# A change to a kernel

A Trainium2 kernel in Tile. Each change is traced through the code before it is run; then its result is given, and at the end why.

## The inputs

From the reference program:

~~~python
D_MODEL = 1024
BATCH = 1
SEQ = 256
DEPTH = 2
BLOCK_Q = 128
EPS = 1e-6
MLA_HEADS = 6
MLA_Q_LORA = 384
MLA_KV_LORA = 256
MLA_NOPE = 64
MLA_ROPE = 32
MLA_V = 64
ROPE_THETA = 10000.0
DSA_HEADS = 5
DSA_DIM = 64
IDX_HEADS = 8
IDX_DIM = 64
DSA_TOPK = 256
SB_HEADS = 5
SB_DIM = 64
REL_BUCKETS = 32
REL_MAX_DIST = 128
D_FF = -(-8 * D_MODEL // (3 * 256)) * 256
PLE_DIM = 256
MIX_WIDTH = MLA_HEADS * MLA_V + DSA_HEADS * DSA_DIM + SB_HEADS * SB_DIM
IN_SPLITS = (MLA_Q_LORA, MLA_KV_LORA, MLA_ROPE,
             DSA_HEADS * DSA_DIM, DSA_DIM, DSA_DIM,
             IDX_HEADS * IDX_DIM, IDX_DIM, IDX_HEADS,
             SB_HEADS * SB_DIM, SB_HEADS * SB_DIM, SB_HEADS * SB_DIM)
D_IN = sum(IN_SPLITS)
N_A = DEPTH // 2
N_B = DEPTH - N_A
HEAD_DIM = 64
MIX_WIDTH_2 = D_MODEL
MEM_HEADS = 4
MEM_WIDTH = MEM_HEADS * HEAD_DIM
MEM_LEN = 256
CONV_CH = MIX_WIDTH_2 - MEM_WIDTH
CONV_K = 3
NSA_HEADS = CONV_CH // HEAD_DIM
NSA_KV_GROUPS = 2
N_BRANCH = 3
CMP_LEN = 32
def setup_inputs(seed=0):
    out = dict(first_inputs(seed))
    for name, value in second_inputs(seed + 1).items():
        if name != "x":
            out[name + "_2"] = value
    return out
def setup_inputs(seed=0):
    import zlib
    import numpy as np
    out = dict(_drawn_inputs(seed))
    spreads = {}
    factors = {'mla_q_norm': 4.439,
     'mla_kv_norm': 2.727,
     'ple_norm': 2.896,
     'b_q_gain_2': 7.959,
     'kv_norm_2': 3.014,
     'k_gain_2': 7.137,
     'cmp_pos_2': 3.652,
     'mem_norm_2': 7.323,
     'mem_q_gain_2': 8.0,
     'mem_k_gain_2': 8.0}
    for name, (base, spread) in spreads.items():
        noise = np.random.default_rng([zlib.crc32(name.encode()), seed]).standard_normal(out[name].shape)
        drawn = base * np.exp(spread * noise) if base else spread * noise
        out[name] = __import__('jax').numpy.asarray(drawn.astype(out[name].dtype))
    for name, factor in factors.items():
        out[name] = (out[name] * factor).astype(out[name].dtype)
    return out
~~~

## The kernel

This version passes the check below. Parts that the changes do not touch are left out, as marked.

~~~python
import math
from contextlib import ExitStack
import numpy as np
import concourse.bass as bass
import concourse.tile as tile
from concourse import mybir
from concourse._compat import with_exitstack
F32 = mybir.dt.float32
F32R = mybir.dt.float32r
AF = mybir.ActivationFunctionType
OP = mybir.AluOpType
AX = mybir.AxisListType
S = 256
EPS = 1e-6
NEG = -1e30
CHUNK = 2048
def rng(*spans):
    return np.concatenate([np.arange(a, b) for a, b in spans])
def fm_chunks(kt, mt):
    out = []
    pairs = max(1, CHUNK // (kt * 256))
    if kt * 256 <= CHUNK:
# ... lines 23 to 34 left out
def tm_chunks(kt, n):
    g = max(1, CHUNK // n)
    return [(k, min(g, kt - k)) for k in range(0, kt, g)]
def pack_fm(w, cols=None):
    if cols is not None:
        w = w[:, cols]
    kt, mt = w.shape[0] // 128, w.shape[1] // 128
    parts = []
    for m, nm, k, nk in fm_chunks(kt, mt):
        b = w[k * 128:(k + nk) * 128, m * 128:(m + nm) * 128]
        parts.append(b.reshape(nk, 128, nm * 128).transpose(1, 0, 2).reshape(-1))
    return np.concatenate(parts)
def pack_tm(w, cols=None):
    if cols is not None:
        w = w[:, cols]
    kt, n = w.shape[0] // 128, w.shape[1]
    parts = []
    for k, nk in tm_chunks(kt, n):
        b = w[k * 128:(k + nk) * 128]
        parts.append(b.reshape(nk, 128, n).transpose(1, 0, 2).reshape(-1))
    return np.concatenate(parts)
def cols_of(v, n):
    return np.ascontiguousarray(v.reshape(n, 128).T)
O_CQ, O_CKV, O_KR, O_DQ, O_DK, O_DV, O_IQ, O_IK, O_IW, O_SQ, O_SK, O_SV = (
    0, 384, 640, 672, 992, 1056, 1120, 1632, 1696, 1704, 2024, 2344)
def win_cols():
    h = lambda o, i, n=1: (o + 64 * i, o + 64 * (i + n))
    krs = ((O_KR + 16, O_KR + 32), (O_KR, O_KR + 16))
    spans = [
        h(O_IK, 0), h(O_IK, 0), h(O_IQ, 0, 8),
        (O_CQ, O_CQ + 384), (O_CKV, O_CKV + 256),
        h(O_SK, 4), (O_KR, O_KR + 32), *krs,
        h(O_SQ, 4), h(O_DQ, 4),
        h(O_SK, 0, 2), h(O_SQ, 0, 2), h(O_SK, 2, 2), h(O_SQ, 2, 2),
        h(O_DQ, 0, 4), h(O_DK, 0), h(O_DK, 0),
    ]
    return rng(*spans)
def uq_cols():
    out = []
    for h in range(6):
        o = 96 * h
        nope = [(o, o + 64)]
        rope = [(o + 64, o + 96), (o + 80, o + 96), (o + 64, o + 80)]
        out += nope + rope if h % 2 == 0 else rope + nope
    return rng(*out)
MIX_ROWS = rng((0, 384), (384, 640), (640, 704), (960, 1024), (704, 960))
def nsa_pairs(base=0):
    return rng(*[s for i in range(6) for s in ((base + 64 * i, base + 64 * i + 64),
                                              (base + 64 * (6 + i), base + 64 * (6 + i) + 64))])
def bucket(d, mx):
    f = np.maximum(d, 1).astype(np.float32)
    big = 16 + (np.log(f / np.float32(16)) / np.float32(math.log(mx / 16)) * np.float32(16)).astype(np.int32)
    return np.where(d < 16, d, np.minimum(big, 31))
class Consts:
    def __init__(self):
        self.at, self.parts, self.n = {}, [], 0
    def add(self, name, a):
        a = np.asarray(a, np.float32)
        full = np.zeros((128, a.shape[1]), np.float32)
        full[:a.shape[0]] = a
        self.at[name] = (self.n, a.shape[1])
        self.parts.append(full)
        self.n += a.shape[1]
    def array(self):
        return np.concatenate(self.parts, axis=1)
# ... lines 100 to 118 left out
def hot_tables():
    c = Consts()
    d = np.maximum(255 - np.arange(384), 0)
    c.add("hot1", bucket(d, 128)[None, :] == np.arange(32)[:, None])
    c.add("hot2", bucket(d, 1024)[None, :] == np.arange(32)[:, None])
    return c
# ... lines 125 to 141 left out
CT = const_tables()
HT = hot_tables()
NT = nsa_tables()
class Gains:
    def __init__(self):
        self.at, self.parts, self.n = {}, [], 0
    def add(self, name, a):
        self.at[name] = (self.n, a.shape[1])
        self.parts.append(a)
        self.n += a.shape[1]
# ... lines 152 to 200 left out
def host_arrays(I):
    A = {}
# ... lines 203 to 247 left out
class Net:
    def __init__(self, ctx, tc, A):
        self.tc, self.nc, self.A = tc, tc.nc, A
        self.specs = specs()
        pool = lambda name, bufs=1, **kw: ctx.enter_context(tc.tile_pool(name=name, bufs=bufs, **kw))
        P = bass.MemoryType.PSUM
        self.keep = pool("keep")
        self.wp = pool("wp", 3)
        self.xp = pool("xp")
        self.tmp = pool("tmp", 2)
        self.dram = pool("dram", space=bass.MemoryType.DRAM)
        self.pacc = pool("pacc", 2, space=P)
        self.ps = pool("ps", 3, space=P)
        self.pt = pool("pt", 2, space=P)
        self.po = pool("po", 1, space=P)
    def consts(self):
        nc, k = self.nc, self.keep
        self.h = k.tile([128, 8, S], F32, name="h")
        nc.sync.dma_start(self.h, self.A["xt"])
        g = self.gains_at
        self.gt = k.tile([128, self.ng], F32, name="gt")
        nc.scalar.dma_start(self.gt, self.A["gains"])
        self.c = k.tile([128, CT.n], F32, name="cst")
# ... lines 271 to 274 left out
        r = k.tile([128, 4, 128], F32R, name="cr")
# ... lines 276 to 280 left out
        o = k.tile([128, 2, 128], F32, name="ones")
# ... lines 282 to 284 left out
        e = k.tile([128, 2], F32, name="eps")
# ... lines 286 to 288 left out
    def gain(self, name, j=0, n=1):
        a = self.gains_at[name][0]
        return self.gt[:, a + j:a + j + n]
    def chunk(self, spec, off, n):
        nc = self.nc
        src = self.A[spec]
        st = self.wp.tile([128, CHUNK], F32, tag="ws", name="ws", bufs=2)
        nc.sync.dma_start(st[:, :n], bass.AP(tensor=src.tensor, offset=src.offset + off, ap=[[n, 128], [1, n]]))
        H = self.wp.tile([128, CHUNK], F32R, tag="wh", name="wh")
        L = self.wp.tile([128, CHUNK], F32R, tag="wl", name="wl")
        nc.scalar.copy(H[:, :n], st[:, :n])
        nc.vector.tensor_tensor(L[:, :n], st[:, :n], H[:, :n], op=OP.subtract)
        return H, L
    def fm(self, spec, x, evac, N=S):
        nc = self.nc
        _, kt, cols = self.specs[spec]
        mt = cols // 128
        xH, xL = x
        off, acc = 0, {}
        for m0, nm, k0, nk in fm_chunks(kt, mt):
            n = nk * nm * 128
            H, L = self.chunk(spec, off, n)
            off += 128 * n
            for m in range(m0, m0 + nm, 2):
                w = min(2, m0 + nm - m)
                if k0 == 0:
                    acc[m] = self.pacc.tile([128, 2, S], F32, tag="acc", name="acc")
                for k in range(nk):
                    for j in range(w):
                        a = k * nm * 128 + (m - m0 + j) * 128
                        for p, (wt, xt) in enumerate(((H, xH), (H, xL), (L, xH))):
                            nc.tensor.matmul(acc[m][:, j, :N], wt[:, a:a + 128], xt[:, k0 + k, :N],
                                             start=(k0 + k == 0 and j == 0 and p == 0),
                                             stop=(k0 + k == kt - 1 and p == 2), skip_group_check=True)
                if k0 + nk == kt:
                    evac(m, w, acc.pop(m)[:, :w, :N])
    def tm(self, spec, x, evac):
        nc = self.nc
        _, kt, cols = self.specs[spec]
        xH, xL = x
        off = 0
        acc = [self.pacc.tile([128, 512], F32, tag="acc", name="acc") for _ in range(2)]
        for k0, nk in tm_chunks(kt, cols):
            n = nk * cols
            H, L = self.chunk(spec, off, n)
            off += 128 * n
            for k in range(nk):
                for b in range(2):
                    for p, (wt, xt) in enumerate(((H, xH), (H, xL), (L, xH))):
                        nc.tensor.matmul(acc[b][:, :cols], xt[:, k0 + k, b * 128:(b + 1) * 128],
                                         wt[:, k * cols:(k + 1) * cols], start=(k0 + k == 0 and p == 0),
                                         stop=(k0 + k == kt - 1 and p == 2))
        for b in range(2):
            evac(b, acc[b][:, :cols])
    def xpair(self, kt, tag="x", pool=None):
        pool = pool or self.xp
        return (pool.tile([128, kt, S], F32R, tag=tag + "H", name=tag + "H"),
                pool.tile([128, kt, S], F32R, tag=tag + "L", name=tag + "L"))
    def split(self, x, sl, src, gain=None):
        nc = self.nc
        H, L = x[0][:, sl], x[1][:, sl]
        if gain is None:
            nc.scalar.copy(H, src)
            nc.vector.tensor_tensor(L, src, H, op=OP.subtract)
        else:
            nc.scalar.activation(H, src, AF.Copy, scale=gain)
            nc.vector.scalar_tensor_tensor(L, src, gain, H, op0=OP.mult, op1=OP.subtract)
    def log_exp(self):
        self.tc.keep_in_program_order(self.nc.scalar.preload_act_table_set("natural_log_exp_and_others"))
    def rsqrt(self, out, src, scale, eps=None):
        nc = self.nc
        self.log_exp()
        nc.scalar.activation(out, src, AF.Ln, bias=(eps if eps is not None else self.eps)[:src.shape[0]], scale=scale)
        nc.scalar.activation(out, out, AF.Exp, scale=-0.5)
    def bank(self, pool=None, tag="s"):
        pool = pool or self.ps
        return pool.tile([128, 512], F32, tag=tag, name="bk")
    def squares(self, src, acc, first):
        nc = self.nc
        if first:
            nc.gpsimd.tensor_tensor(acc, src, src, op=OP.mult)
        else:
            q = self.tmp.tile([128, 2, S], F32, tag="sq", name="sq", bufs=1)
            nc.gpsimd.tensor_tensor(q, src, src, op=OP.mult)
            nc.gpsimd.tensor_tensor(acc, acc, q, op=OP.add)
    def rstd_of(self, acc, n, name, tokens=False):
        nc = self.nc
        bk = self.bank()
        for j in range(2):
            nc.tensor.matmul(bk[:, :S], self.ones, acc[:, j], start=(j == 0), stop=(j == 1))
        rs = self.keep.tile([128, S], F32, tag="rs", name=name, bufs=2)
        self.rsqrt(rs, bk[:, :S], 1.0 / n)
        if not tokens:
            return rs
        bt = self.bank()
        for b in range(2):
            for j in range(2):
                nc.tensor.matmul(bt[:, 2 * b:2 * b + 2], acc[:, j, b * 128:(b + 1) * 128], self.ones[:, :2],
                                 start=(j == 0), stop=(j == 1))
        rt = self.keep.tile([128, 4], F32, tag="rt", name=name + "t", bufs=2)
        self.rsqrt(rt, bt[:, :4], 1.0 / n)
        return rs, rt
    def start_norm(self, *gains):
        self.nacc = self.tmp.tile([128, 2, S], F32, tag="nacc", name="nacc", bufs=1)
        self.nx = [(self.xpair(8, t), g) for g, t in gains]
        return [x for x, _ in self.nx]
    def norm_pair(self, j):
        for x, g in self.nx:
            for k in (2 * j, 2 * j + 1):
                self.split(x, k, self.h[:, k], self.gain(g, k))
        self.squares(self.h[:, 2 * j:2 * j + 2], self.nacc, j == 0)
    def add_h(self, m, w, ps):
        nc = self.nc
        assert w == 2
        nc.vector.tensor_tensor(self.h[:, m:m + 2], self.h[:, m:m + 2], ps, op=OP.add)
        self.norm_pair(m // 2)
    def bc(self, rs, n):
        return rs[:, None, :].to_broadcast([128, n, S])
    def head_norm(self, out, src, gain, eighth=False):
        nc = self.nc
        n, N = src.shape[1], src.shape[2]
        q = self.tmp.tile([128, 2, S], F32, tag="hn", name="hn")[:, :n, :N]
        nc.scalar.activation(q, src, AF.Square)
        bk = self.bank().rearrange("p (a s) -> p a s", a=2)[:, :n, :N]
        for j in range(n):
            nc.tensor.matmul(bk[:, j], self.bd, q[:, j], start=True, stop=True)
        if eighth:
            self.rsqrt(q, bk, 1.0, self.eps64)
        else:
            self.rsqrt(q, bk, 1.0 / 64)
        nc.vector.scalar_tensor_tensor(out, src, gain, q, op0=OP.mult, op1=OP.mult)
    def row_heads(self, pool, heads, score, values, out, scale=1.0, causal=True, gates=None, first=True, last=True):
        nc = self.nc
        wid = (128, 256) if causal else (256, 256)
        W = S + wid[0]
        off = (S, 0)
        q0 = (0, S - wid[0])
        for h in heads:
            mx = pool.tile([128, 2], F32, tag="mx", name="mx", bufs=4)
            sm = pool.tile([128, 2], F32, tag="sm", name="sm", bufs=4)
            bk = self.bank()
            pw = pool.tile([128, W], F32, tag="pw", name="pw", bufs=4)
            pT = pool.tile([128, W], F32, tag="pT", name="pT", bufs=4)
            for qb in (1, 0):
                score(h, qb, bk[:, off[qb]:off[qb] + wid[qb]])
            if causal:
                for qb in (1, 0):
                    nc.vector.tensor_reduce(mx[:, qb:qb + 1], bk[:, off[qb]:off[qb] + wid[qb]], axis=AX.X, op=OP.max,
                                            negate=True)
            else:
                nc.vector.tensor_reduce(mx[:, ::-1], bk.rearrange("p (a s) -> p a s", a=2), axis=AX.X, op=OP.max,
                                        negate=True)
            if scale != 1.0:
                nc.vector.tensor_scalar(mx, mx, scale, None, op0=OP.mult)
            for qb in (1, 0):
                nc.scalar.activation(pw[:, off[qb]:off[qb] + wid[qb]], bk[:, off[qb]:off[qb] + wid[qb]], AF.Exp,
                                     bias=mx[:, qb:qb + 1], scale=scale, accum_out=sm[:, qb:qb + 1])
            nc.vector.reciprocal(sm, sm)
            for qb in (1, 0):
                r = pw[:, off[qb]:off[qb] + wid[qb]]
                if gates is not None:
                    nc.vector.tensor_scalar(r, r, sm[:, qb:qb + 1], gates(h, qb), op0=OP.mult, op1=OP.mult)
                else:
                    nc.vector.tensor_scalar(r, r, sm[:, qb:qb + 1], None, op0=OP.mult)
            bt = self.bank(self.pt, "t")
            for kb in (0, 1):
                for qb in range(2):
                    if wid[qb] > 128 * kb:
                        a = S * kb + qb * 128 - q0[kb]
                        nc.tensor.transpose(bt[:, a:a + 128], pw[:, off[qb] + kb * 128:off[qb] + kb * 128 + 128],
                                            self.ident)
            self.flip = not self.flip
            (nc.scalar.copy if self.flip else nc.vector.tensor_copy)(pT, bt[:, :W])
            for kb in (0, 1):
                nc.tensor.matmul(out(h)[:, q0[kb]:], values(h, kb), pT[:, S * kb:S * kb + S - q0[kb]],
                                 start=(first and kb == 0), stop=(last and kb == 1), skip_group_check=True)
    flip = False
    def bias_tiles(self, pool, hot, rel, nh):
        nc = self.nc
        rt = pool.tile([32, nh], F32, name="rel")
        nc.scalar.dma_start(rt, self.A[rel])
        bk = self.bank()
        nc.tensor.matmul(bk[:nh, :384], rt, hot, start=True, stop=True)
        vec = pool.tile([16, 384], F32, name="vec")
        nc.vector.tensor_copy(vec[:nh], bk[:nh, :384])
        d = self.dram.tile([nh, 384], F32, name="toep" + rel)
        nc.scalar.dma_start(d, vec[:nh])
        return d
    def load_bias(self, pool, tag, d, nh):
        nc = self.nc
        bH = pool.tile([128, nh, S], F32R, tag=tag + "H", name="bH")
        bL = pool.tile([128, nh, S], F32R, tag=tag + "L", name="bL")
        for a in range(0, nh, 2):
            n = min(2, nh - a)
            st = self.tmp.tile([128, 2, S], F32, tag="gu", name="bst", bufs=3)
            nc.scalar.dma_start(st[:, :n], bass.AP(tensor=d.tensor, offset=d.offset + a * 384,
                                                   ap=[[1, 128], [384, n], [1, S]]))
            nc.scalar.copy(bH[:, a:a + n], st[:, :n])
            nc.vector.tensor_tensor(bL[:, a:a + n], st[:, :n], bH[:, a:a + n], op=OP.subtract)
        return bH, bL
    def add_bits(self, out, bits, stop=True):
        self.nc.tensor.matmul(out, self.negI, bits, start=False, stop=stop, skip_group_check=True)
    def attention1(self, i, x):
        nc, acc = self.nc, self.nacc
        with ExitStack() as ctx:
            pool = ctx.enter_context(self.tc.tile_pool(name=f"at{i}", bufs=1))
            mix = self.xpair(8, "m", pool)
            rs, rt = self.rstd_of(acc, 1024, "rs", tokens=True)
            tile_ = lambda n, name, dt=F32: pool.tile([128, n, S], dt, name=name)
            ikq = tile_(5, "ikq")
            cqr, ckr = self.xpair(3, "cq", pool), self.xpair(2, "ck", pool)
            csq = pool.tile([128, 5, S], F32, tag="q6", name="csq")
            yx = tile_(2, "yx")
            sk, sq, dq, dk = tile_(2, "sk"), tile_(2, "sq"), tile_(2, "dq"), tile_(1, "dk")
            rs2 = pool.tile([128, S], F32, name="rs2")
            nc.gpsimd.tensor_tensor(rs2, rs, rs, op=OP.mult)
            def scaled(out, ps, f=None):
                if f is None:
                    nc.vector.tensor_tensor(out, ps, self.bc(rs, ps.shape[1]), op=OP.mult)
                else:
                    nc.vector.scalar_tensor_tensor(out, ps, f, self.bc(rs, ps.shape[1]), op0=OP.mult, op1=OP.mult)
            def lora(j, ps):
                x_, k, name = (cqr, j, "cq") if j < 3 else (ckr, j - 3, "ckv")
                self.split(x_, k, ps, self.gain(f"{name}{i}", k))
                nc.scalar.activation(csq[:, j], ps, AF.Square)
            def evac_in(m, w, ps):
                if m < 4:
# ... lines 516 to 535 left out
            vt = pool.tile([128, 2, 384], F32, name="vt")
            iw = pool.tile([128, 2, 8], F32, name="iw")
            def evac_tm(b, ps):
                nc.vector.tensor_scalar(iw[:, b], ps[:, :8], rt[:, 2 * b:2 * b + 1], 0.125 * 8 ** -0.5,
                                        op0=OP.mult, op1=OP.mult)
                nc.scalar.activation(vt[:, b], ps[:, 8:], AF.Copy, scale=rt[:, 2 * b:2 * b + 1])
            self.fm(f"win{i}", x, evac_in)
            self.tm(f"wtm{i}", x, evac_tm)
# ... lines 544 to 551 left out
            def score(h, qb, out):
                n = 128 * (qb + 1)
                r = 64 if h == 4 else 64 * (h % 2)
                nc.tensor.matmul(out, dqh(h)[:, qb * 128:qb * 128 + 128], dk[r:r + 64, 0, :n], start=True, stop=False,
                                 skip_group_check=True)
                for b in (bH, bL):
                    nc.tensor.matmul(out, self.revR, b[:, h, 256 - n:], start=False, stop=False,
                                     skip_group_check=True)
                self.add_bits(out, drop[:, qb, :n])
            for hs, slot in (((0, 1), 3), ((2, 3), 4), ((4,), 5)):
                o = self.po.tile([128, S], F32, tag="o", name="o")
# ... lines 563 to 570 left out
    def after_lora(self, i, pool, rs, rs2, rt, csq, cqr, ckr, ikq):
# ... lines 572 to 576 left out
        r = pool.tile([128, 2, S], F32, name="rlr")
# ... lines 578 to 581 left out
        self.tabq = pool.tile([128, 2, S], F32, name="tabq")
# ... lines 583 to 590 left out
        t = pool.tile([128, 4], F32, name="rkt")
# ... lines 592 to 596 left out
    def top_keys(self, pool, ikq, iw):
        nc = self.nc
        isc = pool.tile([128, 2, S], F32, name="isc")
        drop = pool.tile([128, 2, S], F32R, name="drop")
        full = pool.tile([128, S], F32, name="cfull")
        nc.gpsimd.memset(full[:, :128], 0.0)
        nc.gpsimd.tensor_copy(full[:, 128:], self.cc("cbits"))
        for qb in (1, 0):
            n = 128 * (qb + 1)
            for g in ((0, 2), (1, 3), (4, 6), (5, 7)):
# ... lines 607 to 611 left out
                rl = self.tmp.tile([128, 2, S], F32, tag="gu", name="rl", bufs=3)[:, :, :n]
# ... lines 613 to 621 left out
            for r in range(8):
                m8 = pool.tile([128, 8], F32, tag="m8", name="m8", bufs=2)
                nc.vector.max(out=m8, in_=v)
                nc.vector.match_replace(out=v, in_to_replace=m8, in_values=v, imm_value=-3e38)
            nc.vector.scalar_tensor_tensor(drop[:, qb, :n], v, -2e38, full[:, 256 - n:], op0=OP.is_gt, op1=OP.max)
        return drop
    def low_rank(self, i, pool, mix, cqr, ckr, yx):
        nc = self.nc
        q6 = pool.tile([128, 6, S], F32, tag="q6", name="q6")
        k6 = pool.tile([128, 6, S], F32, name="k6")
        v6 = pool.tile([128, 2, 384], F32, name="v6")
        kt = pool.tile([128, S], F32, name="krt")
# ... lines 634 to 640 left out
        def evac_q(m, w, ps):
            nc.vector.tensor_tensor(q6[:, m:m + w], ps, self.tabq, op=OP.mult)
        def evac_k(m, w, ps):
            for a in range(2):
                r = 64 * a
                o = k6[r:r + 64, 2 * m + a:2 * (m + w):2]
                nc.vector.tensor_tensor(o, ps[r:r + 64], self.rkv[r:r + 64, None, :].to_broadcast([64, w, S]),
                                        op=OP.mult)
        def evac_v(b, ps):
            nc.scalar.activation(v6[:, b], ps, AF.Copy, scale=self.rkvt[:, 2 * b:2 * b + 1])
        self.fm(f"uq{i}", cqr, evac_q)
        self.fm(f"uk{i}", ckr, evac_k)
        self.tm(f"uv{i}", ckr, evac_v)
        def score(h, qb, out):
            nc.tensor.matmul(out, q6[:, h, qb * 128:qb * 128 + 128], k6[:, h, :128 * (qb + 1)], start=True,
                             stop=False, skip_group_check=True)
            self.add_bits(out[:, 128 * qb:], self.cbits)
        for p in range(3):
            o = self.po.tile([128, S], F32, tag="o", name="o")
            self.row_heads(pool, (2 * p, 2 * p + 1), score, lambda h, kb: v6[:, kb, 64 * h:64 * h + 64],
                           lambda h: o[64 * (h % 2):64 * (h % 2) + 64], scale=96 ** -0.5)
            nc.scalar.copy(mix[0][:, p], o)
            nc.vector.tensor_tensor(mix[1][:, p], o, mix[0][:, p], op=OP.subtract)
    def stick(self, pool, hs, kk, qq, values, mix, slot, base):
        nc = self.nc
        n = len(hs)
        q0 = (0, 128)
        W = S + 128
        wts = []
        for h in hs:
            z = self.bank()[:, :W]
            sp = pool.tile([128, W], F32, tag="pw", name="sp", bufs=4)
            wt = pool.tile([128, W], F32, tag="pT", name="wt", bufs=4)
            for kb in range(2):
                nc.tensor.matmul(z[:, S * kb:S * kb + S - q0[kb]], kk(h)[:, kb * 128:(kb + 1) * 128],
                                 qq(h)[:, q0[kb]:], start=(kb == 0), stop=False, skip_group_check=True)
                self.add_bits(z[:, S * kb:S * kb + 128], self.sbits)
            self.log_exp()
            nc.scalar.activation(sp, z, AF.Abs)
            nc.scalar.activation(sp, sp, AF.Exp, scale=-1.0)
            nc.scalar.activation(sp, sp, AF.Ln, bias=1.0)
            nc.vector.scalar_tensor_tensor(sp, z, 0.0, sp, op0=OP.max, op1=OP.add)
            nc.tensor.matmul(z[:, 128:S], self.nones, sp[:, S:], start=False, stop=False, skip_group_check=True)
            nc.tensor.matmul(z, self.ntri, sp, start=False, stop=True, skip_group_check=True)
            nc.scalar.activation(wt, z, AF.Exp)
            wts.append(wt)
        o = self.po.tile([128, S], F32, tag="o", name="o")
        for a, h in enumerate(hs):
            r = base + 64 * a
            for kb in range(2):
                nc.tensor.matmul(o[r:r + 64, q0[kb]:], values(h, kb), wts[a][:, S * kb:S * kb + S - q0[kb]], start=(kb == 0),
                                 stop=(kb == 1), skip_group_check=True)
        r, e = base, base + 64 * n
        nc.scalar.copy(mix[0][r:e, slot], o[r:e])
        nc.vector.tensor_tensor(mix[1][r:e, slot], o[r:e], mix[0][r:e, slot], op=OP.subtract)
    def ple_in(self, i):
        nc = self.nc
        x = self.xpair(2, "p", self.xp)
        pt = self.tmp.tile([128, 2, S], F32, tag="sq", name="pin", bufs=1)
        nc.scalar.dma_start(pt, self.A["pt"][:, i])
        self.split(x, slice(0, 2), pt)
        pp = self.keep.tile([128, 8, S], F32, tag="pp", name="pp")
        def evac(m, w, ps):
            nc.scalar.copy(pp[:, m:m + w], ps)
        self.fm(f"pp{i}", x, evac)
        return pp
    def ffn1(self, i, x):
        nc, acc = self.nc, self.nacc
        with ExitStack() as ctx:
            pool = ctx.enter_context(self.tc.tile_pool(name=f"ff{i}", bufs=1))
            f = self.xpair(22, "f", pool)
            rs = self.rstd_of(acc, 1024, "rs")
            def evac(m, w, ps):
                t = self.tmp.tile([128, 2, S], F32, tag="gu", name="gu", bufs=3)
                nc.vector.tensor_tensor(t, ps, self.bc(rs, 2), op=OP.mult)
                nc.scalar.activation(t[:, 0], t[:, 0], AF.Silu)
                nc.vector.tensor_tensor(t[:, 0], t[:, 0], t[:, 1], op=OP.mult)
                self.split(f, m // 2, t[:, 0])
            self.fm(f"gu{i}", x, evac)
            nx = self.start_norm((f"ple{i}", "x"))
            self.fm(f"dn{i}", f, self.add_h)
        return nx[0]
    def ple1(self, i, x, pp, nxt):
        nc, acc = self.nc, self.nacc
        rs = self.rstd_of(acc, 1024, "rs")
        nx = self.start_norm(*nxt)
        def evac(m, w, ps):
            t = self.tmp.tile([128, 2, S], F32, tag="gu", name="gu", bufs=3)
            nc.vector.tensor_tensor(t, ps, self.bc(rs, 2), op=OP.mult)
            nc.scalar.activation(t, t, AF.Sigmoid)
            nc.vector.tensor_tensor(t, t, pp[:, m:m + w], op=OP.mult)
            self.add_h(m, w, t)
        self.fm(f"pg{i}", x, evac)
        return nx
    def memory(self):
        nc = self.nc
        with ExitStack() as ctx:
            pool = ctx.enter_context(self.tc.tile_pool(name="mem", bufs=1))
            x = self.xpair(8, "x", pool)
            acc = pool.tile([128, 2, S], F32, name="macc")
            mm = self.keep.tile([128, 8, S], F32, tag="pp", name="mm")
            self.mk, self.mv = (mm[:, 0:2], mm[:, 4:6]), (mm[:, 2:4], mm[:, 6:8])
            for j in range(4):
                m = self.tmp.tile([128, 2, S], F32, tag="gu", name="min", bufs=3)
                nc.scalar.dma_start(m, self.A["memt"][:, 2 * j:2 * j + 2])
                for a in range(2):
                    self.split(x, 2 * j + a, m[:, a], self.gain("mem", 2 * j + a))
                self.squares(m, acc, j == 0)
            rs, rt = self.rstd_of(acc, 1024, "rm", tokens=True)
            for i in range(2):
                k, v = self.mk[i], self.mv[i]
                def evac_k(m, w, ps):
                    nc.vector.tensor_tensor(k, ps, self.bc(rs, 2), op=OP.mult)
                    self.head_norm(k, k, self.gain(f"mk{i}"))
                def evac_v(b, ps):
                    nc.scalar.activation(v[:, b], ps, AF.Copy, scale=rt[:, 2 * b:2 * b + 1])
                self.fm(f"mk{i}", x, evac_k)
                self.tm(f"mv{i}", x, evac_v)
    def mem_attention(self, i, pool, ps, rs, mix):
        nc = self.nc
        q = pool.tile([128, 2, S], F32, name="mq")
        nc.vector.tensor_tensor(q, ps, self.bc(rs, 2), op=OP.mult)
        self.head_norm(q, q, self.gain(f"mq{i}"), eighth=True)
        k, v = self.mk[i], self.mv[i]
        def score(h, qb, out):
            r = 64 * (h % 2)
            nc.tensor.matmul(out, q[r:r + 64, h // 2, qb * 128:(qb + 1) * 128], k[r:r + 64, h // 2], start=True,
                             stop=True)
        def go():
            for p in range(2):
                o = self.po.tile([128, S], F32, tag="o", name="o")
                self.row_heads(pool, (2 * p, 2 * p + 1), score, lambda h, kb: v[:, kb, 64 * h:64 * h + 64],
                               lambda h: o[64 * (h % 2):64 * (h % 2) + 64], causal=False)
                self.split(mix, 6 + p, o)
        return go
    def conv_layer(self, x):
        nc, acc = self.nc, self.nacc
        with ExitStack() as ctx:
            pool = ctx.enter_context(self.tc.tile_pool(name="conv", bufs=1))
            mix = self.xpair(8, "m", pool)
            rs = self.rstd_of(acc, 1024, "rs")
            y = pool.tile([128, 6, S], F32, name="y")
            def evac(m, w, ps):
                if m == 0:
                    self.mem_attention(0, pool, ps, rs, mix)()
                elif m < 14:
                    j = m // 2 - 1
                    t = self.tmp.tile([128, 2, S], F32, tag="gu", name="gu", bufs=3)
                    nc.vector.tensor_tensor(t, ps, self.bc(rs, 2), op=OP.mult)
                    v, o = t[:, 0], y[:, j]
                    nc.vector.tensor_tensor(v, v, t[:, 1], op=OP.mult)
                    nc.vector.tensor_scalar(o, v, self.gain("conv2", j), None, op0=OP.mult)
                    for d in (1, 2):
                        nc.vector.scalar_tensor_tensor(o[:, d:], v[:, :S - d], self.gain(f"conv{2 - d}", j), o[:, d:],
                                                       op0=OP.mult, op1=OP.add)
                else:
                    j = m - 14
                    t = self.tmp.tile([128, 2, S], F32, tag="gu", name="gu", bufs=3)
                    nc.vector.tensor_tensor(t, ps, self.bc(rs, 2), op=OP.mult)
                    nc.vector.tensor_tensor(t, t, y[:, j:j + 2], op=OP.mult)
                    self.split(mix, slice(j, j + 2), t)
            self.fm("ain", x, evac)
            nx = self.start_norm(("mlp0", "x"))
            self.fm("out0", mix, self.add_h)
        return nx[0]
    def mlp(self, i, x, nxt):
        nc, acc = self.nc, self.nacc
        with ExitStack() as ctx:
            pool = ctx.enter_context(self.tc.tile_pool(name=f"mlp{i}", bufs=1))
            f = self.xpair(32, "f", pool)
            rs = self.rstd_of(acc, 1024, "rs")
            def evac(m, w, ps):
                t = self.tmp.tile([128, 2, S], F32, tag="gu", name="gu", bufs=3)
                nc.vector.scalar_tensor_tensor(t, ps, 0.0, self.bc(rs, 2), op0=OP.max, op1=OP.mult)
                nc.scalar.activation(t, t, AF.Square)
                self.split(f, slice(m, m + 2), t)
            self.fm(f"up{i}", x, evac)
            if nxt:
                nx = self.start_norm(*nxt)
                self.fm(f"md{i}", f, self.add_h)
                return nx
            def last(m, w, ps):
                nc.vector.tensor_tensor(self.h[:, m:m + 2], self.h[:, m:m + 2], ps, op=OP.add)
                nc.sync.dma_start(self.A["out"][:, m:m + 2], self.h[:, m:m + 2])
            self.fm(f"md{i}", f, last)
    def shared(self, keep, pool, x, rs, rt):
        nc = self.nc
        u = pool.tile([128, 4, S], F32, name="u")
        self.ksw = keep.tile([128, 2, S], F32, name="ksw")
        self.vsw = keep.tile([128, 2, S], F32, name="vsw")
        def evac(m, w, ps):
            if m < 4:
                nc.vector.tensor_tensor(u[:, m:m + w], ps, self.bc(rs, w), op=OP.mult)
            else:
                nc.vector.tensor_tensor(self.ksw, ps, self.bc(rs, w), op=OP.mult)
                for b in range(2):
                    self.head_norm(self.ksw[:, b:b + 1], self.ksw[:, b:b + 1], self.gain(f"kg{b + 1}"))
        def evac_v(b, ps):
            nc.scalar.activation(self.vsw[:, b], ps, AF.Copy, scale=rt[:, 2 * b:2 * b + 1])
        self.fm("skv", x, evac)
        self.tm("svv", x, evac_v)
        c2 = pool.tile([128, 2, 2, 64], F32, name="c2")
        nc.scalar.dma_start(c2, self.A["c2"])
        self.kcbd = keep.tile([128, 2, 16], F32, name="kcbd")
        self.vcbd = keep.tile([128, 2, 64], F32, name="vcbd")
        nc.gpsimd.memset(self.kcbd, 0.0)
        pos = self.gain("pos", 0, 32).rearrange("p (k j) -> p k j", k=2)
        for kv in range(2):
            f = pool.tile([128, 16, 32], F32, tag="fl", name="fl", bufs=2)
            nc.gpsimd.memset(f, 0.0)
            for a in range(2):
                r = slice(64 * a, 64 * a + 64)
                for e in range(2):
                    o = f[r, 8 * e:8 * e + 8].rearrange("p j (g c) -> p g j c", g=2)[:, :, :, :15]
                    src = u[r, 2 * kv:2 * kv + 2].rearrange("p g (c j a) -> p g j c a", j=8, a=2)[:, :, :, e:e + 15, a]
                    nc.vector.tensor_tensor(o, src, pos[r, kv, None, 8 * e:8 * e + 8, None]
                                            .to_broadcast([64, 2, 8, 15]), op=OP.add)
            fx = (pool.tile([128, 16, 32], F32R, tag="fH", name="fH", bufs=2),
                  pool.tile([128, 16, 32], F32R, tag="fLo", name="fL", bufs=2))
            self.split(fx, slice(0, 16), f)
            hid = pool.tile([128, 2, 32], F32, tag="hid", name="hid", bufs=2)
            def evac_h(m, w, ps):
                nc.scalar.activation(hid[:, m:m + w], ps, AF.Gelu_apprx_tanh)
            self.fm(f"c1{kv}", fx, evac_h, N=32)
            bk = self.bank()
            if kv == 0:
                for g in range(2):
                    for t in range(2):
                        nc.tensor.matmul(bk[64 * g:64 * g + 64, :16], c2[:, 0, t], hid[:, t, 16 * g:16 * g + 16],
                                         start=(t == 0), stop=(t == 1))
                kc = pool.tile([128, 1, 16], F32, name="kc")
                nc.vector.tensor_copy(kc[:, 0], bk[:, :16])
                self.head_norm(kc, kc, self.gain("kg0"))
                for g in range(2):
                    nc.vector.tensor_copy(self.kcbd[64 * g:64 * g + 64, g, :15], kc[64 * g:64 * g + 64, 0, :15])
            else:
                rep = pool.tile([128, 2, 4, 32], F32, name="hrep")
                nc.vector.tensor_copy(rep, hid[:, :, None, :].to_broadcast([128, 2, 4, 32]))
                for t in range(2):
                    nc.tensor.matmul(bk[:, :64], rep[:, t].rearrange("p a c -> p (a c)"), c2[:, 1, t], start=(t == 0),
                                     stop=(t == 1))
                for g in range(2):
                    nc.vector.tensor_scalar(self.vcbd[:, g], bk[:, :64], self.gm[:, g:g + 1], None, op0=OP.mult)
    def cn(self, n):
        return self.cnsa[:, NT.at[n][0]:NT.at[n][0] + NT.at[n][1]]
    def nsa_layer(self, x):
        nc, acc = self.nc, self.nacc
        with ExitStack() as ctx:
            pool = ctx.enter_context(self.tc.tile_pool(name="nsa", bufs=1))
            mix = self.xpair(8, "m", pool)
            rs, rt = self.rstd_of(acc, 1024, "rs", tokens=True)
            gm = pool.tile([128, 2], F32, name="gm")
            a = NT.at["gmask"][0]
            nc.scalar.dma_start(gm, self.A["cnsa"][:, a:a + 2])
            self.gm = gm
            q = pool.tile([128, 6, S], F32, name="q")
            gr = pool.tile([36, S], F32, name="gr")
            gates = pool.tile([128, 2, 36], F32, name="gates")
            mp = []
            def evac(m, w, ps):
                if m == 0:
                    self.mem_attention(1, mp[0], ps, rs, mix)()
                elif m < 8:
                    nc.vector.tensor_tensor(q[:, m - 2:m], ps, self.bc(rs, w), op=OP.mult)
                    self.head_norm(q[:, m - 2:m], q[:, m - 2:m], self.gain("bq"), eighth=True)
                else:
                    nc.vector.tensor_tensor(gr, ps[:36, 0], rs[:36], op=OP.mult)
                    bk = self.bank()
                    for b in range(2):
                        nc.tensor.transpose(bk[:, 64 * b:64 * b + 36], gr[:, b * 128:(b + 1) * 128], self.ident[:36, :36])
                    b2 = bk[:, :128].rearrange("p (b c) -> p b c", b=2)[:, :, :36]
                    nc.scalar.activation(gates, b2, AF.Exp, scale=-1.0)
                    nc.vector.tensor_scalar(gates, gates, 1.0, None, op0=OP.add)
                    nc.vector.reciprocal(gates, gates)
            with self.tc.tile_pool(name="bmem", bufs=1) as sub:
                mp.append(sub)
                self.fm("bin", x, evac)
            with self.tc.tile_pool(name="shared", bufs=1) as sub:
                xk = self.xpair(8, "y", sub)
                for k in range(8):
                    self.split(xk, k, self.h[:, k], self.gain("kv", k))
                self.shared(pool, sub, xk, rs, rt)
            with self.tc.tile_pool(name="nsab", bufs=1) as sub:
                self.nsa(sub, q, gates, mix)
            nx = self.start_norm(("mlp1", "x"))
            self.fm("out1", mix, self.add_h)
        return nx[0]
    def nsa(self, pool, q, gates, mix):
        nc = self.nc
        self.cnsa = pool.tile([128, NT.n], F32, name="cnsa")
        nc.scalar.dma_start(self.cnsa, self.A["cnsa"])
        bH, bL = self.load_bias(pool, "b", self.toep2, 12)
        gate = lambda br: gates.rearrange("p b (g i r) -> p b i g r", g=2, r=3)[:, :, :, :, br]
        tb = pool.tile([128, 12, 4], F32, name="tb")
        nc.gpsimd.memset(tb, 0.0)
        for c in range(4):
            nc.scalar.dma_start(tb[32 * c:32 * c + 32, :, c], self.A["rel2"])
        hot = self.cn("hotc").rearrange("p (c s) -> p c s", c=4)
        inv = pool.tile([128, 2, 16], F32R, name="cinv")
        nc.vector.tensor_copy(inv, self.cn("cinv").rearrange("p (b c) -> p b c", b=2))
        val = self.cn("cval").rearrange("p (b c) -> p b c", b=2)
        pc = pool.tile([128, 2, 12, 16], F32, name="pc")
        m12 = pool.tile([128, 2, 12], F32, name="m12")
        for qb in range(2):
            bk = self.bank()[:, :192].rearrange("p (h c) -> p h c", h=12)
            qs = slice(qb * 128, qb * 128 + 128)
            for c in range(4):
                nc.tensor.matmul(bk[:, :, 4 * c:4 * c + 4], hot[:, c, qs], tb, start=(c == 0), stop=False,
                                 skip_group_check=True)
            for i in range(6):
                nc.tensor.matmul(bk[:, 2 * i:2 * i + 2], q[:, i, qs], self.kcbd, start=False, stop=False,
                                 skip_group_check=True)
            self.add_bits(bk, inv[:, qb, None, :].to_broadcast([128, 12, 16]))
            p, m = pc[:, qb], m12[:, qb]
            ex = lambda a: a[:, :, None].to_broadcast([128, 12, 16])
            nc.vector.tensor_reduce(m, bk, axis=AX.X, op=OP.max)
            nc.vector.tensor_tensor(p, bk, ex(m), op=OP.subtract)
            nc.scalar.activation(p, p, AF.Exp)
            nc.vector.tensor_reduce(m, p, axis=AX.X, op=OP.add)
            nc.vector.reciprocal(m, m)
            m2 = m.rearrange("p (i g) -> p i g", g=2)
            nc.vector.tensor_tensor(m2, m2, gate(0)[:, qb], op=OP.mult)
            nc.vector.tensor_tensor(p, p, ex(m), op=OP.mult)
            nc.vector.tensor_tensor(p, p, val[:, qb, None, :].to_broadcast([128, 12, 16]), op=OP.mult)
        pcT = pool.tile([128, 2, S], F32, name="pcT")
        for t, n in ((0, 4), (1, 2)):
            bk = self.bank(self.pt, "t")
            for qb in range(2):
                nc.tensor.transpose(bk[:32 * n, qb * 128:(qb + 1) * 128],
                                    pc[:, qb, 8 * t:8 * t + 2 * n].rearrange("p h c -> p (h c)"), self.ident)
            nc.vector.tensor_copy(pcT[:32 * n, t], bk[:32 * n, :S])
        vb = self.vcbd.rearrange("p g d -> p (g d)")
        for i in range(6):
            o = self.po.tile([128, S], F32, tag="o", name="o")
            r = 32 * (i % 4)
            nc.tensor.matmul(o, vb[r:r + 32], pcT[r:r + 32, i // 4], start=True, stop=False, skip_group_check=True)
            for b in range(2):
                def score(g, qb, out):
                    n, rr = 128 * (qb + 1), slice(64 * g, 64 * g + 64)
                    nc.tensor.matmul(out, q[rr, i, qb * 128:qb * 128 + 128], self.ksw[rr, b, :n], start=True,
                                     stop=False, skip_group_check=True)
                    for bt in (bH, bL):
                        nc.tensor.matmul(out, self.revR, bt[:, 2 * i + g, 256 - n:], start=False, stop=False,
                                         skip_group_check=True)
                    self.add_bits(out[:, 128 * qb:], self.cbits)
                self.row_heads(pool, (0, 1), score,
                               lambda g, kb: self.vsw[:, kb, 128 * b + 64 * g:128 * b + 64 * g + 64],
                               lambda g: o[64 * g:64 * g + 64],
                               gates=lambda g, qb: gate(b + 1)[:, qb, i, g:g + 1], first=False, last=(b == 1))
            self.split(mix, i, o)
    def run(self):
        self.consts()
        with ExitStack() as ctx:
            pool = ctx.enter_context(self.tc.tile_pool(name="pre", bufs=2))
            hot = pool.tile([32, HT.n], F32, name="hot")
# ... lines 996 to 1022 left out
def net_kernel(ctx: ExitStack, tc: tile.TileContext, A, gains):
    net = Net(ctx, tc, A)
    net.gains_at, net.ng = gains.at, gains.n
    net.run()
def kernel(**inputs):
    import concourse.bacc as bacc
    from concourse.bass_utils import run_bass_kernel_spmd
    I = {k: np.asarray(v) for k, v in inputs.items()}
    arrays = host_arrays(I)
    nc = bacc.Bacc("TRN2", target_bir_lowering=False, num_devices=1)
    A = {k: nc.dram_tensor(f"in_{k}", v.shape, mybir.dt.from_np(v.dtype), kind="ExternalInput").ap()
         for k, v in arrays.items()}
    A["out"] = nc.dram_tensor("out", (128, 8, S), F32, kind="ExternalOutput").ap()
# ... lines 1036 to 1041 left out
~~~

## The check

Each version is built for the chip and then run in the instruction-level simulator with its race detector on. The run must end, and the outputs must be finite and agree with the reference within bounds. A version can fail by a data race, a semaphore race, a deadlock, NaN or inf, wrong values, a read of memory that it has not written, or a refusal by the build. The simulator fills memory that was never written with NaN and refuses most reads of bytes that still belong to an earlier tile. Tile gives a tile its slot at its first write; tiles of one tag take their slots in the order in which the code first writes them, while other ready work may be reordered; a deadlock over slots is found when the kernel is built.

## Change 1, to the kernel above

~~~diff
--- before.py
+++ after.py
@@ -354,7 +354,12 @@
             nc.scalar.activation(H, src, AF.Copy, scale=gain)
             nc.vector.scalar_tensor_tensor(L, src, gain, H, op0=OP.mult, op1=OP.subtract)
     def log_exp(self):
-        self.tc.keep_in_program_order(self.nc.scalar.preload_act_table_set("natural_log_exp_and_others"))
+        if not self.have_log_exp:
+            self.tc.keep_in_program_order(self.nc.scalar.preload_act_table_set("natural_log_exp_and_others"))
+        self.have_log_exp = True
+    have_log_exp = False
+    def other_table(self):
+        self.have_log_exp = False
     def rsqrt(self, out, src, scale, eps=None):
         nc = self.nc
         self.log_exp()
@@ -710,6 +715,7 @@
             pool = ctx.enter_context(self.tc.tile_pool(name=f"ff{i}", bufs=1))
             f = self.xpair(22, "f", pool)
             rs = self.rstd_of(acc, 1024, "rs")
+            self.other_table()
             def evac(m, w, ps):
                 t = self.tmp.tile([128, 2, S], F32, tag="gu", name="gu", bufs=3)
                 nc.vector.tensor_tensor(t, ps, self.bc(rs, 2), op=OP.mult)
@@ -724,6 +730,7 @@
         nc, acc = self.nc, self.nacc
         rs = self.rstd_of(acc, 1024, "rs")
         nx = self.start_norm(*nxt)
+        self.other_table()
         def evac(m, w, ps):
             t = self.tmp.tile([128, 2, S], F32, tag="gu", name="gu", bufs=3)
             nc.vector.tensor_tensor(t, ps, self.bc(rs, 2), op=OP.mult)
@@ -860,7 +867,14 @@
             self.split(fx, slice(0, 16), f)
             hid = pool.tile([128, 2, 32], F32, tag="hid", name="hid", bufs=2)
             def evac_h(m, w, ps):
-                nc.scalar.activation(hid[:, m:m + w], ps, AF.Gelu_apprx_tanh)
+                t = self.tmp.tile([128, 2, 32], F32, tag="hn", name="ge")
+                nc.scalar.activation(t, ps, AF.Square)
+                nc.vector.tensor_scalar(t, t, 0.044715, 1.0, op0=OP.mult, op1=OP.add)
+                nc.vector.tensor_tensor(t, t, ps, op=OP.mult)
+                nc.scalar.activation(t, t, AF.Exp, scale=-2 * math.sqrt(2 / math.pi))
+                nc.vector.tensor_scalar(t, t, 1.0, None, op0=OP.add)
+                nc.vector.reciprocal(t, t)
+                nc.vector.tensor_tensor(hid[:, m:m + w], t, ps, op=OP.mult)
             self.fm(f"c1{kv}", fx, evac_h, N=32)
             bk = self.bank()
             if kv == 0:
~~~

### Trace

1. The diff, hunk by hunk.
- Hunk 1: `log_exp` emits the preload only when `have_log_exp` is False. It adds the class attribute `have_log_exp` and the method `other_table`. It touches only the ScalarE instruction stream.
- Hunk 2: `ffn1` calls `other_table()` after `rstd_of`.
- Hunk 3: `ple1` calls `other_table()` after `start_norm`.
- Hunk 4: `evac_h` replaces one `Gelu_apprx_tanh` with seven instructions. It adds tile `t` [128, 2, 32] F32 in pool `tmp`, tag "hn". It reads `ps` (pool `pacc`, tag "acc") three times, writes `hid`, and adds an `Exp` with scale -1.5958.

2. The flag, run by hand. The first `rsqrt` finds False, emits the preload and sets True. Later calls from `rstd_of`, `head_norm` and `stick` emit nothing. In `ffn1`, `rstd_of` runs first and `other_table()` then clears the flag. The Silu evacuations call no `log_exp`; `split` and `add_h` use only copies, Copy activations and vector or GpSimd work. The next call is `rstd_of` in `ple1`, which preloads, and the flag is cleared again before the Sigmoid evacuations. The next layer's `rstd_of` preloads. In the printed code every Silu or Sigmoid group is followed by a preload before the next Ln. The Gelu, the third outside function, is removed by hunk 4.

3. Does a dropped preload leave a function without its table? The Trainium skill, "ScalarE: Activation LUTs", warns that a function missing from the active set gives a wrong result without a fault, and states that a compiler pass normally places a load before each activation that needs one. The kernel already depends on such placement: `AF.Silu` and `AF.Sigmoid` have no preload of their own. Independently, the explicit flag matches the traced order by step 2, and the set `natural_log_exp_and_others` holds both Exp and Ln. Any activation in the left-out lines of `after_lora`, `top_keys` or `run` cannot be traced. The preload names no tile, so its removal takes away no data wait, only entries in the `keep_in_program_order` chain. This suspicion closes on `self.other_table()` in both callers.

4. Shapes and banks in `evac_h`. `fm` passes `acc.pop(m)[:, :w, :N]` with N=32. The old line wrote `hid[:, m:m + w]` into `hid` [128, 2, 32], and `hid[:, t, ...]` is read for t = 0, 1. `fm_chunks` is partly left out; with m=0, w=2 `ps` is [128, 2, 32] and matches `t`. The `acc` tile is 2 × 256 × 4 = 2048 bytes per partition, one bank. Columns 0..31 of each half were written by the matmuls with `acc[m][:, j, :N]`, and only those are read.

5. Operand legality. `activation(t, ps, AF.Square)` is ScalarE reading PSUM and writing SBUF. `tensor_tensor(t, t, ps)` and `tensor_tensor(hid[...], t, ps)` each take exactly one PSUM input on VectorE, the permitted maximum. No GpSimd instruction touches `ps`. All operands start at partition 0 and are fp32. The scale of the `Exp` is a float immediate.

6. Ordering on `ps` and `t`. ScalarE reads the bank in `Square`; VectorE reads it first in `tensor_tensor(t, t, ps)`, which needs `t` from `tensor_scalar`, which needs `Square` complete. The two engines' reads of the bank are therefore chained through `t`. The `Exp` touches SBUF only. `t` is written whole by `Square` before any read, and Tile places the waits for each read-after-write.

7. Slots of tag "hn". `tmp` has bufs=2, and neither `head_norm` nor the new tile overrides it. The slot stays at the maximum, 2048 bytes against the new 256, so no space is added. Order of first writes in `shared`: two `head_norm` tiles for `ksw`, `ge` for kv=0, the `head_norm` tile for `kc`, `ge` for kv=1. Each tile's last reader depends only on earlier tiles: `ge` ends at the write to `hid`, before `kc` exists. Two slots carry this sequence without a cycle.

8. The formula. The tanh form is 0.5·x·(1 + tanh u) with u = sqrt(2/π)·(x + 0.044715·x³), which equals x / (1 + exp(-2u)). The code forms t = x², then 0.044715·x² + 1, then times x, then exp(-1.5958·t), plus 1, reciprocal, times x. For x = 1: t = 1.0447, exp(-1.667) = 0.1888, result 0.841, the right value. The algebra is exact.

9. Range of the `Exp`. Can the intermediate overflow? fp32 exp overflows above 88.72, so x + 0.044715·x³ < -55.6 is the condition. At x = -10 the sum is -10 - 44.7 = -54.7, giving an argument of 87.3, still finite. At x = -10.1 the sum is -10.1 - 46.07 = -56.2, an argument of 89.6, which gives inf. No line between `tensor_tensor(t, t, ps, op=OP.mult)` and the `Exp` clamps `t`. The old single activation had no such intermediate.

10. Size of x. `ps` is the product of the `c1{kv}` weights with `f`. `f` is `src + pos`, where `src` comes from `u = ps * rs` of `fm("skv", ...)` on `xk`, split with gain "kv". The inputs multiply `kv_norm_2` by 3.014 and `cmp_pos_2` by 3.652. The weight draws are not printed, so the spread is an estimate: with base gains near 1 and weights scaled by fan-in, `u` has deviation near 3, and x has about 3, more with the scaled `pos`. The contraction is 16 × 128 = 2048 long. The live values number 128 × 2 × 30 = 7680 per kv, 15360 in all. The threshold -10.06 is 3.35 deviations at a spread of 3.0, a tail of about 4e-4, so about 6 elements are expected past it. At a spread of 3.5 it is 2.9 deviations and about 30 elements. At a spread of 2.5 it is 4 deviations and about 0.5 elements. Overflow is likely, though it rests on the estimated spread.

11. What follows the inf. `t + 1` is inf, `reciprocal` gives 0, and 0 · x with finite x is -0, the correct limit of the function. `hid` would end finite, so the final output holds no NaN from this path. The inf exists in `t` after the `Exp` and after the add, which is an inf on the way. The padding columns 15 and 31 have `f` = 0 from the memset, so x = 0 and the result there is 0. Large positive x gives exp → 0 and result x, with no hazard.

12. Weighing. Table handling, operand rules, PSUM ordering, slots and algebra all close on quoted lines. The one open fault is the unclamped `nc.scalar.activation(t, t, AF.Exp, scale=-2 * math.sqrt(2 / math.pi))`, which is independent of schedule and overflows once any pre-activation falls below about -10.06. The scaled gains make that probable at kv=0 or kv=1. A pass remains possible if no value reaches the threshold, or if the transient inf is tolerated because the reciprocal removes it. The forecast is an inf met on the way, in `t`.

Verdict before the run: it produces NaN or inf (chance of passing: 36 in 100).

### Result

The version produced NaN or inf.

~~~text
NonfiniteError: dt.float32@ge_11949_set:[[64, 128], [1, 64]]_acted has 1 nonfinite elements, 0.01220703125%
~~~

## Trying a fix

Step 9 found this fault. The message names tile `ge` after an activation, 128 by 64 elements, with 1 nonfinite, which is 1/8192 or 0.01220703125%. The repair must bound `t` from below before the `Exp`, where the result is already negligible.

~~~diff
--- before.py
+++ after.py
@@ -872,4 +872,5 @@
                 nc.vector.tensor_scalar(t, t, 0.044715, 1.0, op0=OP.mult, op1=OP.add)
                 nc.vector.tensor_tensor(t, t, ps, op=OP.mult)
+                nc.vector.tensor_scalar(t, t, -40.0, None, op0=OP.max)
                 nc.scalar.activation(t, t, AF.Exp, scale=-2 * math.sqrt(2 / math.pi))
                 nc.vector.tensor_scalar(t, t, 1.0, None, op0=OP.add)
~~~

With `t` at least -40 the exponent is at most 63.9, so the exponential stays near 5e27 and its reciprocal is a normal fp32 number. Clamped inputs give about 1e-27 in magnitude, against a true value near zero. One in-place VectorE instruction joins the chain and no tile or bank is added. The remaining risk is a fault that the stop hid, such as table placement in left-out lines; that weighs little. Chance of passing: 93 in 100.

The patched version passed the check.

The run confirms that bounding `t` at -40.0 cures the fault: the `Exp` stays finite and the outputs agree; the patched version was not run on a chip. It gives up exact tiny values for `x` below about -8.9. It does not prove the flag in left-out lines, nor each hunk alone. The same form stands unclamped in `nc.scalar.activation(gates, b2, AF.Exp, scale=-1.0)`, which passed on these inputs and could take a like clamp.

## Why change 1 failed

The deciding rule comes from the message: a nonfinite activation result stops the run, even where later lines would remove it. Before the change `AF.Gelu_apprx_tanh` protected these lines, since it wrote no exponential to a tile.

On a chip (not run), `t + 1` followed by `reciprocal` would give 0 and a correct `hid` if `Exp` saturates to inf and the reciprocal of inf is 0; neither is established here, so harm is unsettled.

The trace in hindsight. Step 9 decided it. Step 10 rested on a guessed spread, the weight draws not being printed; the message shows one element in the first tile that overflowed, where the run stopped, so the total over both `kv` trips is not known. The result settles the doubt of steps 11 and 12: the transient inf is not tolerated. Step 4 leaned on the left-out part of `fm_chunks` for w=2, which the patched version, with the same lines on `t` and `ps`, bears out; the 64 columns in the message are only the declared shape of `t`. Step 3 could not trace left-out activations; the patched version keeps the `have_log_exp` lines unchanged and passes.

To carry over. When a single table activation is rewritten as a chain through `Exp`, compute the input at which scale times argument passes 88.72 and compare it with the spread that the input gain factors produce. A later `reciprocal` does not save the run, since the simulator stops at the nonfinite activation result.
